# A change to a kernel

A Trainium2 kernel in raw Bass. Each change is traced through the code before it is run; then its result is given, and at the end why.

## The inputs

From the reference program:

~~~python
D_MODEL = 2048
BATCH = 1
SEQ = 512
DEPTH = 1
DEC_BATCH = 1
DEC_SEQ = 32
PAST_LEN = 512
CHUNK = 64
CONV_DIM = D_MODEL // 2
CONV_WIDTH = 31
GLA_HEADS = 4
GLA_DK = D_MODEL // 16
GLA_DV = D_MODEL // 8
GLA_RANK = 16
GLA_TAU = 16.0
QK_DIM = GLA_HEADS * GLA_DK
V_DIM = GLA_HEADS * GLA_DV
IN_COLS = 2 * CONV_DIM + 2 * QK_DIM + 2 * V_DIM + GLA_RANK
PEER_HEADS = 8
PEER_NKEYS = 128
PEER_TOPK = 16
PEER_DKEY = 256
PEER_BLOCK = 128
N_EXPERTS = PEER_NKEYS * PEER_NKEYS
LN_EPS = 1e-5
ALPHA = (2.0 * DEPTH) ** 0.25
BETA = (8.0 * DEPTH) ** -0.25
kernel_name = 'hymba_conformer_gla_peer_stream'
_drawn_inputs = setup_inputs
def setup_inputs(seed: int = 0) -> dict:
    key = jax.random.key(seed)
    ks = jax.random.split(key, 24)
    nrm = lambda i, shape, s: jax.random.normal(ks[i], shape, jnp.float32) * s
    dsc = D_MODEL ** -0.5
    w_in = jnp.concatenate([
        nrm(0, (DEPTH, D_MODEL, CONV_DIM), dsc * BETA),
        nrm(1, (DEPTH, D_MODEL, CONV_DIM), dsc),
        nrm(2, (DEPTH, D_MODEL, 2 * QK_DIM), dsc),
        nrm(3, (DEPTH, D_MODEL, V_DIM), dsc * BETA),
        nrm(4, (DEPTH, D_MODEL, V_DIM + GLA_RANK), dsc),
    ], axis=-1)
    return {
        'x_prompt': nrm(5, (BATCH, SEQ, D_MODEL), 1.0),
        'x_sample': nrm(6, (DEC_BATCH, DEC_SEQ, D_MODEL), 1.0),
        'state_conv': nrm(7, (DEPTH, DEC_BATCH, CONV_WIDTH - 1, CONV_DIM), 0.5),
        'state_gla': nrm(8, (DEPTH, DEC_BATCH, GLA_HEADS, GLA_DK, GLA_DV), 0.5),
        'w_in': w_in,
        'conv_w': nrm(9, (DEPTH, CONV_WIDTH, CONV_DIM), CONV_WIDTH ** -0.5),
        'conv_b': nrm(10, (DEPTH, CONV_DIM), 0.02),
        'conv_ln_g': 1.0 + nrm(11, (DEPTH, CONV_DIM), 0.02),
        'conv_ln_b': nrm(12, (DEPTH, CONV_DIM), 0.02),
        'gla_gate_w': nrm(13, (DEPTH, GLA_RANK, QK_DIM), GLA_RANK ** -0.5),
        'gla_gate_b': 1.0 + nrm(14, (DEPTH, QK_DIM), 0.1),
        'gla_norm_g': 1.0 + nrm(15, (DEPTH, V_DIM), 0.02),
        'w_out': nrm(16, (DEPTH, D_MODEL, D_MODEL), dsc * BETA),
        'ln1_g': 1.0 + nrm(17, (DEPTH, D_MODEL), 0.02),
        'ln1_b': nrm(18, (DEPTH, D_MODEL), 0.02),
        'peer_w_query': nrm(19, (DEPTH, D_MODEL, PEER_HEADS * PEER_DKEY), dsc),
        'peer_sub_keys': nrm(20, (DEPTH, PEER_HEADS, 2, PEER_NKEYS, PEER_DKEY // 2), (PEER_DKEY // 2) ** -0.5),
        'peer_u': nrm(21, (DEPTH, N_EXPERTS, D_MODEL), dsc),
        'peer_v': nrm(22, (DEPTH, N_EXPERTS, D_MODEL), BETA),
        'ln2_g': 1.0 + nrm(23, (DEPTH, D_MODEL), 0.02),
        'ln2_b': jax.random.normal(jax.random.fold_in(key, 99), (DEPTH, D_MODEL), jnp.float32) * 0.02,
    }
def setup_inputs(seed=0):
    import zlib
    import numpy as np
    out = dict(_drawn_inputs(seed))
    spreads = {}
    factors = {'conv_ln_g': 3.089,
     'conv_ln_b': 3.152,
     'gla_norm_g': 3.164,
     'ln2_g': 2.882,
     'ln2_b': 2.846}
    for name, (base, spread) in spreads.items():
        noise = np.random.default_rng([zlib.crc32(name.encode()), seed]).standard_normal(out[name].shape)
        drawn = base * np.exp(spread * noise) if base else spread * noise
        out[name] = __import__('jax').numpy.asarray(drawn.astype(out[name].dtype))
    for name, factor in factors.items():
        out[name] = (out[name] * factor).astype(out[name].dtype)
    return out
~~~

## The kernel

This version passes the check below. Parts that the changes do not touch are left out, as marked.

~~~python
from contextlib import ExitStack
import numpy as np
import concourse.bass as bass
from concourse import mybir
from concourse.alu_op_type import AluOpType as ALU
F32 = mybir.dt.float32
F32R = mybir.dt.float32r
BF16 = mybir.dt.bfloat16
U32 = mybir.dt.uint32
I32 = mybir.dt.int32
ACT = mybir.ActivationFunctionType
AX = mybir.AxisListType.X
P = 128
TP, TS = 512, 32
T = TP + TS
TH = T // 2
TQ = T // 4
D = 2048
KT = D // P
CONV, CW = 1024, 31
CT = CONV // P
# ... lines 22 to 24 left out
HEADS, DK, DV, RANK = 4, 128, 256, 16
# ... lines 26 to 37 left out
SLOTS = PH * TOPK
# ... lines 39 to 65 left out
class Counts:
# ... lines 67 to 74 left out
    def inc(self, ins, sem):
        ins.then_inc(sem, 1)
        self.base[sem.name] = self.base.get(sem.name, 0) + 1
    def done(self, ins, sem):
        self.inc(ins, sem)
        self.eng.wait_ge(sem, self.value(sem))
    def lag(self, ins, sem):
        self.inc(ins, sem)
# ... lines 83 to 93 left out
        self.before = dict(self.c.base)
# ... lines 95 to 104 left out
def program(nc, xT, w_in, w_f, w_out, w_q, u_t, v_t, conv_state, conv_w, conv_vec, gla_state,
            gate_w, gate_b, norm_g, ln_vec, sub_keys, ident_in, iota_in, masks_in,
            y_out, conv_p, conv_s, gla_p, gla_s, g_dram, h_dram, yf_dram, hf_dram):
    ctx = ExitStack()
    with ctx:
# ... lines 110 to 112 left out
        def sem(name):
            return ctx.enter_context(nc.semaphore(name))
        ROW = T * 4
# ... lines 116 to 124 left out
        mh = at("mh", [P, KT, T], F32R, M0)
        ml = at("ml", [P, KT, T], F32R, M1)
# ... lines 127 to 132 left out
        iota = at("iota", [P, P], F32, C0 + 1024)
        cvec = at("cvec", [P, 3, CT], F32, C0 + 1536)
        gb = at("gb", [P, HEADS], F32, C0 + 1632)
        ng = at("ng", [P, HEADS * 2], F32, C0 + 1664)
# ... lines 137 to 147 left out
        gw = at("gw", [RANK, HEADS, P], F32, S0 + 1792)
# ... lines 149 to 156 left out
        hf = at("hf", [P, CT, T], F32, M1 + CT * ROW)
# ... lines 158 to 173 left out
        tmp = [at(f"tmp{u}", [P, T], F32, S0 + 15872 + u * ROW) for u in range(2)]
# ... lines 175 to 213 left out
        s_tok = at("s_tok", [P, 1], F32, S0 + o + 5 * SLOTS * 4)
# ... lines 215 to 232 left out
        fsq = [at(f"fsq{u}", [P, T], F32, G0 + (2 + u) * ROW) for u in range(2)]
        XT = HK * TH * 4
        t1h, t1l, t2h = [at(n, [P, HK, TH], F32R, M0 + 4 * ROW + j * XT) for j, n in enumerate(("t1h", "t1l", "t2h"))]
        t2l, t4h, t4l = [at(n, [P, HK, TH], F32R, M1 + j * XT) for j, n in enumerate(("t2l", "t4h", "t4l"))]
        xt_raw = at("xt_raw", [P, HK, TH], F32, M1 + 3 * XT)
        wraw2 = at("wraw2", [P, KT, P], F32, M1 + 3 * XT)
        assert 4 * ROW + 3 * XT == KT * ROW and 4 * XT == KT * ROW
        ps = ctx.enter_context(nc.psum_tensor("ps", [P, 8, 512], F32))
        x_in = [sem(f"x_in{i}") for i in range(4)]
        consts_in, wf_in, keys_in = sem("consts_in"), sem("wf_in"), sem("sub_keys_in")
        w_in_s = [sem("w_slot0_in"), sem("w_slot1_in")]
        whi, wlo = sem("w_hi_split"), sem("w_lo_split")
        mm = sem("tile_mm_done")
        x_hi, x_lo = sem("x_hi_split"), sem("x_lo_split")
        f_mm, f_out, z_out, ones_set = sem("f_mm"), sem("f_out"), sem("z_out"), sem("ones_set")
        dve, act = sem("dve_step"), sem("act_step")
        gz_mm, soft, gz_ra, gz_rd = sem("gate_mm"), sem("softplus"), sem("gate_read_act"), sem("gate_read_dve")
        vt_mm, vt_out, kt_mm, kt_out = sem("v_turned"), sem("v_out"), sem("k_turned"), sem("k_out")
        dist_s, decay_s, qke, sc_mm, sc_out = (
            sem("distances"), sem("decays"), sem("qk_decayed"), sem("score_mm"), sem("score_out"))
        qb_s, kd_s, p_mm, p_out, o_mm, o_out, rs_mm, head_out = (
            sem("q_from_start"), sem("k_to_end"), sem("kv_mm"), sem("states"), sem("o_mm"), sem("o_out"),
            sem("rms_mm"), sem("head_done"))
        gs_in, st_out = sem("gla_state_in"), sem("gla_state_out")
        cst_in, cst_out = sem("conv_state_in"), sem("conv_state_out")
        sg_s, glu_s, yf_s, csq_s, csq_u, yf_st, cst_s, cmean_mm, stat_s, ycn_s, ysilu_s, mixh_s, mix_s, mixc_s = (
            sem("gate_sigmoid"), sem("glu_done"), sem("conv_done"), sem("conv_square"),
            sem("conv_square_used"), sem("conv_stored"),
# ... lines 261 to 267 stand in the diff
            sem("norm1_mean_mm"), sem("x2_normed"), sem("x2_scaled"), sem("x2_hi"), sem("x2_ready"),
            sem("score_pad_set"))
        inv_s, root_s = sem("inverse_variance"), sem("inverse_deviation")
        q_out, s_mm, s_out, topk_s, gd_s, ge_s, picks_s = (
            sem("q_out"), sem("key_scores"), sem("key_scores_out"), sem("head_picked"), sem("gate_diff"),
            sem("gate_exp"), sem("picks_ready"))
        zero_set, g_zero, g_ids, g_put, pk_s = (
            sem("zeros_set"), sem("g_cleared"), sem("g_indices"), sem("g_scattered"), sem("rest_packed"))
        h_st = [sem("h_stored0"), sem("h_stored1")]
        g_in = [sem(f"g_pair{q}_in") for q in range(EG // 2)]
        h_in = [sem(f"h_pair{q}_in") for q in range(EG // 2)]
        h_out, w_s, y_add = sem("gelu_out"), sem("w_pair_ready"), sem("y_added")
        xt_s, xt_hi, xt_lo = sem("x_sum"), sem("x_sum_hi"), sem("x_sum_lo")
        op_sum, op_hi, op_lo, prod = sem("operand_sum"), sem("operand_hi"), sem("operand_lo"), sem("product_done")
        part_s, blk_sum, blk_h = sem("partial_moved"), sem("block_summed"), sem("block_gelu")
        pair_in = [sem(f"pair_slot{b}_in") for b in range(3)]
        x2_st = [sem(f"x2_stored{u}") for u in range(NX)]
        acc_in = [sem(f"acc_in{j}") for j in range(4)]
        wp_s, wh_s = sem("w_pair_product"), sem("w_pair_hi")
        wp0_s, wh0_s, w0_s = sem("w_first_product"), sem("w_first_hi"), sem("w_first_ready")
        q_spread, rms_used = sem("deviation_spread"), sem("rms_used")
        n2_sq, n2_used, n2_st, n2_mm, n2_dve, n2_pool, n2_out, y_st = (
            sem("norm2_square"), sem("norm2_square_used"), sem("norm2_sums"), sem("norm2_mean_mm"),
            sem("norm2_by_dve"), sem("norm2_by_pool"), sem("norm2_out"), sem("y_stored"))
        POOL_K = range(2, KT, 3)
# ... lines 293 to 312 left out
        NZ, NCV, NO, NQ = 6 * HEADS, 2 * CT, KT, 2 * PH
        A_OUT, A_Q, A_U = NZ + NCV, NZ + NCV + NO, NZ + NCV + NO + NQ
        BLK = 10
        assert BLK * HEADS == A_OUT and 2 * HEADS == CT
        A_V = A_U + KU
        D0 = A_V
        halves = [slice(h * TH, (h + 1) * TH) for h in range(2)]
        e_state, e_sample = NPAD + TP, NPAD + TP + NPAD
        LAST = HEADS - 1
# ... lines 322 to 330 left out
        def yr(u):
            return ps[:, 4 + 2 * u:6 + 2 * u, 0:TH]
        QB = 6
        def quarter(q):
            return slice(q * TQ, (q + 1) * TQ)
# ... lines 336 to 339 left out
        def f(ap):
            return ap.bitcast(F32)
# ... lines 342 to 359 left out
        def _(sp):
# ... lines 361 to 372 left out
            for dst, src in ((ident, ident_in), (iota, iota_in), (cvec, conv_vec), (gb, gate_b), (ng, norm_g),
# ... lines 374 to 497 left out
        def _(pool):
            nc.gpsimd.memset(ones[:], 1.0).then_inc(ones_set, 1)
            def lo(n, u, freed):
# ... lines 501 to 503 left out
                for k in range(0, KT, 4):
                    part = slice(k, k + 4)
                    ins = nc.gpsimd.tensor_tensor(wl[:, u, part], wraw[:, u, part], f(wh[:, u, part]), ALU.subtract)
# ... lines 507 to 514 left out
            for c in range(CT):
                pool.wait_ge(mixh_s, c + 5)
                nc.gpsimd.tensor_tensor(ml[:, c], yf[:, c], f(mh[:, c]), ALU.subtract).then_inc(mixc_s, 1)
# ... lines 518 to 521 left out
            for k in range(KT):
                pool.wait_ge(x2h_s, k + 1)
                nc.gpsimd.tensor_tensor(xl[:, k], x2t[k % NX][:], f(xh[:, k]), ALU.subtract).then_inc(x2_s, 1)
# ... lines 525 to 539 left out
            for b in range(NB):
                to, fr = slice(b * RT, (b + 1) * RT), slice(b * XSLOTS, min(SLOTS, (b + 1) * XSLOTS))
# ... lines 542 to 568 left out
            pool.wait_ge(root_s, HEADS + 4)
            for i, k in enumerate(POOL_K):
                nc.gpsimd.tensor_tensor(acc[:, k], acc[:, k], fsum1[:], ALU.subtract).then_inc(n2_pool, 1)
# ... lines 572 to 574 left out
        def _(pe):
# ... lines 576 to 612 left out
            def quarter_sums(s, bank, j, first=True, last=True):
                for q in range(4):
                    ins = mat(ps[32 * q:32 * q + 32, bank, j * TQ:(j + 1) * TQ], ones[:, 0:32], s[:, quarter(q)],
                              start=first, stop=last)
                return ins
            def norm_mm(s1, s2, bank, wait, value, done):
# ... lines 619 to 621 left out
                for i in range(2):
                    ins = mat(yr(0)[:, i], ones[:], s1[:, halves[i]], start=True, stop=True)
                ins.then_inc(done, 1)
            def spread(dev, n, to):
                pe.wait_ge(root_s, n)
                for q in range(4):
                    ins = mat(to[:, q // 2, q % 2 * TQ:(q % 2 + 1) * TQ],
                              ident[:, 32 * q:32 * q + 1].to_broadcast([P, P]), dev, start=True, stop=True)
                ins.then_inc(q_spread, 1)
# ... lines 631 to 669 left out
            def gla(h):
# ... lines 671 to 722 left out
                pe.wait_ge(qb_s, h + 1)
                pe.wait_ge(p_out, 2 * h + 2)
                def o_ps(v, c, t0, n):
                    return ps[:, 4 + v, t0:t0 + n] if c < NC else ps[:, 6, v * TS:(v + 1) * TS]
                def o_scores(v):
                    for c, t0, n in chunks:
                        mat(o_ps(v, c, t0, n), vN[0:n, c, v * P:(v + 1) * P], scT[0:n, c, 0:n],
                            start=(c == 0 or (c == NC and v == 0)), stop=False)
                def o_states(v):
                    for c, t0, n in chunks[1:]:
                        ins = mat(o_ps(v, c, t0, n), state[:, c % NC, v * P:(v + 1) * P], qe[1][:, t0:t0 + n],
                                  start=False, stop=(c == NC - 1 or (c == NC and v == 1)))
                    return ins
                o_scores(0)
                conv_piece(h, 5)
                o_scores(1)
                o_states(0)
                conv_piece(h, 6)
                ins = o_states(1)
                ins.then_inc(o_mm, 1)
                conv_piece(h, 7)
                pe.wait_ge(o_out, h + 1)
                if h == LAST:
                    pe.wait_ge(z_out, NZ - 1)
                    quarter_sums(ke[0], 0, 0, True, False)
# ... lines 748 to 755 stand in the diff
                        ins = mat(ps[:, 4 + i, 0:TH], ones[:], ke[v][:, halves[i]], start=(v == 0), stop=(v == 1))
                ins.then_inc(rs_mm, 1)
                for i in range(8, 16):
                    if h + 1 == LAST and i == 12:
                        gates(LAST)
                    conv_piece(h, i)
            pe.wait_ge(x_lo, 4)
            pe.wait_ge(ones_set, 1)
            for c in range(2):
                for gate in range(2):
                    job(gate, n_conv(c) + gate, xh, xl, zr(gate), conv_waits(c, gate))
            for h in range(HEADS):
                if h < LAST:
                    head_job(h, 0)
                gla(h)
            def w_out_k(k):
                if k >= CT:
                    pe.wait_ge(mix_s, (k - CT) // 2 + 1)
                else:
                    pe.wait_ge(mixc_s, k + 1)
            pe.wait_ge(z_out, NZ)
            for k in range(CT, KT, 2):
# ... lines 778 to 783 stand in the diff
            for u in range(2):
                job(u, A_OUT + u, mh, ml, zr(u), [], w_out_k, ks=range(CT - 4, CT), begin=False)
            with pe.Fori(1, NO // 2) as i:
                for u in range(2):
                    job(u, i * 2 + (A_OUT + u), mh, ml, zr(u), [(r_s, i * 2 + (u - 1))])
            norm_mm(sum1, sum2, QB, rst_s, 1, rmean_mm)
            spread(tmp[1][:, 0:TQ], HEADS + 2, yr(1))
            def x2_k(k):
                pe.wait_ge(x2_s, k + 1)
            def q_job(u, n):
                job(u, n + A_Q, xh, xl, zr(u), [(q_out, n - 1)])
            def key_scores(u, n):
                pe.wait_ge(q_out, n + 1)
                if not (isinstance(n, int) and n < 2):
                    pe.wait_ge(s_out, n - 1)
                for tt, (t0, m) in enumerate(TOPK_TILES):
                    o_ps = ps[0:m, 4 + 2 * u, tt * P:tt * P + P] if tt < 4 else ps[0:m, 5 + 2 * u, 0:P]
                    key = skT[:, n] if isinstance(n, int) else skT[:, bass.ds(n, 1)].rearrange("p o c -> p (o c)")
                    ins = mat(o_ps, qT[:, u, t0:t0 + m], key, start=True, stop=True)
                ins.then_inc(s_mm, 1)
            for k in range(KT - 6):
                for u in range(2):
                    job(u, A_Q + u, xh, xl, zr(u), [(r_s, NO)], x2_k, ks=range(k, k + 1), begin=(k == 0), end=False)
            for u in range(2):
                job(u, A_Q + u, xh, xl, zr(u), [], x2_k, ks=range(KT - 6, KT), begin=False)
# ... lines 809 to 926 left out
                    ins.then_inc(y_turn, 1)
            norm_mm(fsum1, fsum2, QB, n2_st, 1, n2_mm)
            spread(fsq[1][:, 0:TQ], HEADS + 3, yr(1))
            spread(fsq[1][:, 0:TQ], HEADS + 3, zr(0))
        @block.scalar
        def _(a):
            C = Counts(a)
            go = nc.scalar.activation
            def hi(n, u, freed):
                a.wait_ge(w_in_s[u], n * 8 + (16 - 8 * u))
                if freed is not None:
                    a.wait_ge(mm, freed)
                go(wh[:, u], wraw[:, u], ACT.Copy).then_inc(whi, 1)
            a.sem_inc(h_out, 2)
            for i in range(4):
                a.wait_ge(x_in[i], 16)
                go(xh[:, 4 * i:4 * i + 4], x_raw[:, 4 * i:4 * i + 4], ACT.Copy).then_inc(x_hi, 1)
            hi(0, 0, None)
            hi(1, 1, None)
            a.wait_ge(f_mm, 1)
            go(parts(flr[:]), ps[0:RANK, 4:6, 0:TH], ACT.Copy).then_inc(f_out, 1)
            a.wait_ge(consts_in, 16 * 9)
            def root(buf, n):
                a.wait_ge(inv_s, n + 1)
                go(buf[:], buf[:], ACT.Sqrt).then_inc(root_s, 1)
# ... lines 952 to 957 stand in the diff
            a.wait_ge(x_lo, 4)
            a.dma_start(cst[:], conv_state).then_inc(cst_in, 16)
            def conv_value(c):
                n = n_conv(c)
                a.wait_ge(mm, n + 1)
                hi(n + 2, 0, None)
            def conv_gate(c):
                n, e = n_conv(c) + 1, c % 2
                a.wait_ge(mm, n + 1)
                if c >= 2:
                    a.wait_ge(yf_s, c - 1)
                go(ext[:, e, NPAD:NPAD + TH], ps[:, 2, 0:TH], ACT.Sigmoid)
                go(ext[:, e, NPAD + TH:e_state], ps[:, 3, 0:TP - TH], ACT.Sigmoid)
                go(ext[:, e, e_sample:EXT], ps[:, 3, TP - TH:TH], ACT.Sigmoid).then_inc(sg_s, 1)
                hi(n + 2, 1, None)
            def conv_square(c):
                a.wait_ge(yf_s, c + 1)
                a.dma_start(yf_dram[c], yfb[:, c % 2]).then_inc(yf_st, 16)
                if c:
                    a.wait_ge(csq_u, c)
                go(csq[:], yfb[:, c % 2], ACT.Square).then_inc(csq_s, 1)
            for c in range(2):
                conv_value(c)
                conv_gate(c)
            def evict(h, j, rounds=True):
# ... lines 983 to 986 left out
                if h and j == 2:
                    a.wait_ge(hf_st, 16 * h)
                go(parts(z[:, j]), zr(j % 2), ACT.Silu if j >= 4 else ACT.Copy,
# ... lines 990 to 996 left out
            def gla(h):
                nxt = 2 * h + 2 if h + 1 < HEADS else None
                if h:
                    a.wait_ge(head_out, h)
                    a.dma_start(hf_dram[:, 2 * h - 2:2 * h], z[:, 2:4]).then_inc(hf_st, 16)
                evict(h, 0)
                a.wait_ge(gz_mm, h + 1)
                C.done(go(parts(qe[0][:]), yr(0), ACT.Abs, bias=gb[:, h:h + 1]), gz_ra)
# ... lines 1005 to 1030 left out
                go(vN[:, 0:NC].rearrange("p (b c) v -> p b (c v)", c=2), ps[0:CH, 4:8, :], ACT.Copy).then_inc(vt_out, 1)
                a.wait_ge(vt_mm, 2 * h + 2)
                go(vN[0:TS, NC], ps[0:TS, 4, 0:DV], ACT.Copy).then_inc(vt_out, 1)
                a.wait_ge(kt_mm, h + 1)
                go(kdN[:, 0:NC].rearrange("p (b c) v -> p b (c v)", c=4), ps[0:CH, 4:6, :], ACT.Copy)
                go(kdN[0:TS, NC], ps[0:TS, 6, 0:P], ACT.Copy).then_inc(kt_out, 1)
                if nxt:
                    conv_value(nxt)
                else:
                    evict(h, 4)
                a.wait_ge(p_out, 2 * h + 2)
                a.dma_start(gla_p[:, h], state[:, NC]).then_inc(st_out, 16)
                a.dma_start(gla_s[:, h], s_new[:]).then_inc(st_out, 16)
                conv_square(2 * h + 1 if nxt else 2 * h)
                if not nxt:
                    a.dma_start(conv_p, cpo[:, 0]).then_inc(cst_out, 16)
                    a.dma_start(conv_s, cpo[:, 1]).then_inc(cst_out, 16)
                a.wait_ge(o_mm, h + 1)
                if h + 1 < HEADS:
                    gla_state_in(h + 1)
                for v in range(2):
                    go(z[:, 2 + v, 0:TP], ps[:, 4 + v, :], ACT.Copy)
                    go(ke[v][:, 0:TP], ps[:, 4 + v, :], ACT.Square)
                go(z[:, 2:4, TP:T], ps[:, 6, 0:2 * TS].rearrange("p (v t) -> p v t", v=2), ACT.Copy)
                for v in range(2):
                    ins = go(ke[v][:, TP:T], ps[:, 6, v * TS:(v + 1) * TS], ACT.Square)
                ins.then_inc(o_out, 1)
                if not nxt:
                    conv_square(CT - 1)
# ... lines 1060 to 1073 stand in the diff
                if nxt and nxt + 1 < CT - 1:
                    conv_value(nxt + 1)
# ... lines 1076 to 1088 stand in the diff
                    go(yf[:, c], yf[:, c], ACT.Silu, scale=cvec[:, 1, c:c + 1],
                       bias=cvec[:, 2, c:c + 1]).then_inc(ysilu_s, 1)
                if c:
                    a.wait_ge(ysilu_s, c)
                    go(mh[:, c - 1], yf[:, c - 1], ACT.Copy).then_inc(mixh_s, 1)
            def mix_tile(i, t0, u):
                a.wait_ge(mm, i * 2 + (t0 + u + A_OUT + 1))
                hi(i * 2 + (t0 + u + A_OUT + 2), u, None)
                a.wait_ge(r_s, i * 2 + (t0 + u + 1))
                a.wait_ge(rsq_u, i * 2 + (t0 + u + 1))
                go(sq[:], r1[:, bass.ds(i * 2 + (t0 + u), 1)].rearrange("p o t -> p (o t)"),
                   ACT.Square).then_inc(rsq_s, 1)
            with C.loop(NO // 4, {}) as i:
                for u in range(2):
                    mix_tile(i, 0, u)
                    a.wait_ge(zero_set, 1)
                    for j in range(2):
                        g = g_rows[bass.ds(i * 4 + (2 * u + j), 1)].rearrange("o j e t -> (o j) e t")
                        for e in (0, 4):
                            a.dma_start(g[:, e:e + 4], zeros[:]).then_inc(g_zero, 16)
            with C.loop(NO // 4, {}) as i:
                for u in range(2):
                    mix_tile(i, NO // 2, u)
            root_quarters(tmp[1][:, 0:TQ], HEADS + 1)
            def x2_scale(k):
# ... lines 1114 to 1116 left out
            def x2_round(k):
                a.wait_ge(x2a_s, k + 1)
                go(xh[:, k], x2t[k % NX][:], ACT.Copy).then_inc(x2h_s, 1)
# ... lines 1120 to 1127 left out
            def q_evict(u, n, hi_next):
# ... lines 1129 to 1131 left out
                go(parts(qT[:, u]), zr(u), ACT.Copy).then_inc(q_out, 1)
                if hi_next:
                    hi(n + (A_Q + 2), u, None)
            def score_evict(n, slot, first=False):
# ... lines 1136 to 1138 left out
                go(sc[:, slot, 0:4].rearrange("p q k -> p (q k)"), ps[:, 4 + 2 * (slot % 2), :], ACT.Copy)
                go(sc[0:RT, slot, 4], ps[0:RT, 5 + 2 * (slot % 2), 0:P], ACT.Copy).then_inc(s_out, 1)
# ... lines 1141 to 1161 left out
            def x_sum_hi(to, n):
                a.wait_ge(xt_s, n)
                go(to, xt_raw[:], ACT.Copy).then_inc(xt_hi, 1)
            def op_round(kind, i):
# ... lines 1166 to 1175 left out
                go(op_part(wh, q), op_src(kind, i), ACT.Copy).then_inc(op_hi, 1)
# ... lines 1177 to 1204 left out
            for i in range(NP):
# ... lines 1206 to 1208 left out
                go(hblk(i, 0, 0), bank(1), ACT.Copy).then_inc(part_s, 1)
# ... lines 1210 to 1221 left out
            for e in range(EG):
                a.wait_ge(wp0_s, e + 1)
                go(Wh[0][:, e], wt[:, e % 2], ACT.Copy).then_inc(wh0_s, 1)
                if e == 3:
                    a.wait_ge(prod, NOPS)
                    hi(A_V + 1, 1, None)
            pair_out(NP - 1)
            def w_round(g, v, q):
                a.wait_ge(wp_s, g * (EG // 2) + (EG // 2 + q + 1))
                go(Wh[v][:, 2 * q:2 * q + 2], wt[:], ACT.Copy).then_inc(wh_s, 1)
            def v_rounds(g, v, at=PROD_AT):
                for m in range(EG):
                    hi(g * EG + (A_V + m + 2), m % 2, g * KT + (A_V + 2 * m + 2))
                    if m in at:
                        w_round(g, v, at.index(m))
            v_rounds(0, 1, PROD_AT0)
            v_rounds(1, 0)
            with a.Fori(1, (NG - 2) // 2) as i:
                for v in range(2):
                    v_rounds(i * 2 + v, 1 - v)
            v_rounds(NG - 2, 1)
            for m in range(EG):
                n = (NG - 1) * EG + m
                if m + 2 < EG:
                    hi(A_V + n + 2, m % 2, A_V + 2 * n + 2)
                for k in (2 * m, 2 * m + 1):
                    a.wait_ge(y_add, AHEAD + (NG - 1) * KT + k + 1)
# ... lines 1249 to 1257 stand in the diff
                if k in POOL_K:
                    a.wait_ge(n2_pool, 2 * POOL_K.index(k) + 2)
                else:
                    a.wait_ge(n2_dve, k + 1 - len([j for j in POOL_K if j < k]))
                go(acc[:, k], acc[:, k], ACT.Identity, scale=lvec[:, 2, k:k + 1],
                   bias=lvec[:, 3, k:k + 1]).then_inc(n2_out, 1)
            a.wait_ge(y_st, 16 * (KT // 2))
            a.wait_ge(st_out, 32 * HEADS)
            a.wait_ge(cst_out, 32)
            a.wait_ge(g_zero, 16 * 2 * NG)
            for v in range(2):
                a.wait_ge(h_st[v], 32 * (NKEY // 4))
        @block.vector
        def _(v_):
            C = Counts(v_)
            tt_, ts_, stt_, cp = (nc.vector.tensor_tensor, nc.vector.tensor_scalar,
                                  nc.vector.scalar_tensor_tensor, nc.vector.tensor_copy)
            def one(ap):
                return ap.rearrange("p o t -> p (o t)")
            v_.sem_inc(y_add, AHEAD)
            C.base[y_add.name] = AHEAD
            v_.sem_inc(rsq_u, 1)
            C.base[rsq_u.name] = 1
            for i in range(4):
                s = slice(4 * i, 4 * i + 4)
                v_.wait_ge(x_hi, i + 1)
                C.inc(tt_(xl[:, s], x_raw[:, s], f(xh[:, s]), ALU.subtract), x_lo)
            v_.wait_ge(x_lo, 4)
            v_.wait_ge(f_mm, 1)
            C.done(nc.vector.memset(keep[:], 1.0), dve)
            nc.vector.memset(keep[:, 0:TP:CH], 0.0)
            nc.vector.memset(keep[:, TP:TP + 1], 0.0)
            C.done(nc.vector.memset(scT[:], 0.0), dve)
            v_.wait_ge(consts_in, 16 * 9)
            def blocks(ap, l):
# ... lines 1293 to 1298 stand in the diff
                    conv_rows(c1)
                    conv_taps(c1, 0, 4)
                v_.wait_ge(gz_ra, h + 1)
                C.done(ts_(parts(bcum[:]), yr(0), gb[:, h:h + 1], 0.0, ALU.add, ALU.min), gz_rd)
                if h < LAST:
                    conv_add_square(c1 - 1)
                    conv_rows(c1)
                    conv_taps(c1, 0, 4)
                v_.wait_ge(soft, h + 1)
                C.done(tt_(ke[0][:], bcum[:], qe[0][:], ALU.subtract), dve)
                C.done(nc.vector.tensor_tensor_scan(bcum[:], keep[:], ke[0][:], 0.0, ALU.mult, ALU.add), dve)
                def distances(l):
                    b, n, m = blocks(bcum, l)
                    d, _, _ = blocks(dist[l % 2], l)
                    mid = b[:, :, 0, m - 1:m].to_broadcast([P, n, m])
                    tt_(d[:, :, 0], mid, b[:, :, 0], ALU.subtract)
                    C.done(tt_(d[:, :, 1], b[:, :, 1], mid, ALU.subtract), dist_s)
                def take_scores(l):
                    v_.wait_ge(sc_mm, 7 * h + l + 1)
                    b = 4 + 2 * (l % 2)
                    m8 = masks[:, l:l + 1].to_broadcast([CH, NC, CH])
                    src = ps[0:CH, b, :].rearrange("p (c t) -> p c t", c=NC)
                    if l == 0:
                        C.done(tt_(scT[:, 0:NC], src, m8, ALU.mult), sc_out)
                        return
# ... lines 1324 to 1345 left out
                tt_(dist[0][:, 0:TP].rearrange("p (c t) -> p c t", c=NC),
                    end[:, :, CH - 1:CH].to_broadcast([P, NC, CH]), end, ALU.subtract)
                C.done(tt_(dist[0][:, TP:T], bcum[:, T - 1:T].to_broadcast([P, TS]), bcum[:, TP:T], ALU.subtract),
# ... lines 1349 to 1364 left out
                    conv_rows(CT - 1)
                    conv_taps(CT - 1, 0, 12)
                v_.wait_ge(p_mm, 2 * h + 1)
                v_.wait_ge(st_out, 32 * h)
                C.done(cp(state[:, 1], ps[:, 4, 0:DV]), dve)
                for c in range(1, NC):
                    e = c * CH + CH - 1
                    C.done(stt_(state[:, c + 1], state[:, c], qe[0][:, e:e + 1],
                                ps[:, 4 + c // 2, (c % 2) * DV:(c % 2 + 1) * DV], ALU.mult, ALU.add),
                           p_out if c == NC - 1 else dve)
                v_.wait_ge(gs_in, 16 * (h + 1))
                v_.wait_ge(p_mm, 2 * h + 2)
                C.done(stt_(s_new[:], state[:, 0], qe[0][:, T - 1:T], ps[:, 4, 0:DV], ALU.mult, ALU.add), p_out)
                conv_add_square(c1)
                if h == HEADS - 1:
                    conv_taps(CT - 1, 12, CW)
                    conv_end(CT - 1)
                    conv_add_square(CT - 1)
                    v_.sem_inc(cst_s, 1)
                else:
                    glu(c1 + 1)
                v_.wait_ge(rs_mm, h + 1)
                if h == LAST:
                    r = tmp[0][:, 3 * TQ:4 * TQ]
                    C.done(ts_(r, ps[:, 0, 0:TQ], 1.0 / DV, EPS, ALU.mult, ALU.add), dve)
# ... lines 1390 to 1399 stand in the diff
                    v_.wait_ge(root_s, C.base[inv_s.name])
                    for v in range(2):
                        C.done(stt_(z[:, 2 + v], z[:, 2 + v], ng[:, 2 * h + v:2 * h + v + 1], qe[0][:],
                                    ALU.mult, ALU.mult), dve)
                v_.wait_ge(z_out, 6 * h + 6)
                for v in range(2):
                    j = 2 * h + v
                    to = hf[:, j] if h == HEADS - 1 else z[:, 2 + v]
                    C.done(tt_(to, z[:, 2 + v], z[:, 4 + v], ALU.mult), head_out if v else dve)
            def glu(c):
                e = c % 2
                v_.wait_ge(mm, n_conv(c) + 1)
                v_.wait_ge(sg_s, c + 1)
                for r, src in ((slice(NPAD, NPAD + TH), ps[:, 0, 0:TH]),
                               (slice(NPAD + TH, e_state), ps[:, 1, 0:TP - TH])):
                    tt_(ext[:, e, r], src, ext[:, e, r], ALU.mult)
                r = slice(e_sample, EXT)
                C.done(tt_(ext[:, e, r], ps[:, 1, TP - TH:TH], ext[:, e, r], ALU.mult), glu_s)
            def conv_rows(c):
                e = c % 2
                C.done(cp(ext[:, e, e_state:e_sample], cst[:, c]), dve)
                cp(cpo[:, 0, c], ext[:, e, TP:TP + NPAD])
                C.done(cp(cpo[:, 1, c], ext[:, e, EXT - NPAD:EXT]), dve)
            def conv_taps(c, w0, w1):
                for w in range(w0, w1):
# ... lines 1425 to 1431 left out
                    C.lag(ins, tap_s)
            def conv_end(c):
# ... lines 1434 to 1436 left out
                v_.wait_ge(tap_s, C.value(tap_s))
# ... lines 1438 to 1440 left out
            def conv_add_square(c):
                v_.wait_ge(csq_s, c + 1)
                C.done(tt_(csum2[:], csum2[:], csq[:], ALU.add), csq_u)
            def quarter_stats(n, t, d, bank, moved):
                m, v = t[:, 0:TQ], t[:, TQ:2 * TQ]
                C.done(ts_(m, ps[:, bank, 0:TQ], 1.0 / n, None, ALU.mult), dve)
                C.done(tt_(v, m, m, ALU.mult), dve)
                C.done(stt_(d, ps[:, bank, TQ:2 * TQ], 1.0 / n, v, ALU.mult, ALU.subtract), moved)
                C.done(ts_(d, d, 0.0, EPS, ALU.max, ALU.add), dve)
                C.done(nc.vector.reciprocal(d, d), inv_s)
            def norm_stats(n, t, dev, mean, spreads):
                quarter_stats(n, t, dev[:, 0:TQ], QB, dve)
                v_.wait_ge(mean, 2)
                v_.wait_ge(q_spread, spreads)
            v_.wait_ge(cst_in, 16)
            for e in range(2):
                nc.vector.memset(ext[:, e, 0:NPAD], 0.0)
            nc.vector.memset(csum1[:], 0.0)
            C.done(nc.vector.memset(csum2[:], 0.0), dve)
            glu(0)
            for h in range(HEADS):
                if h < LAST:
                    conv_rows(2 * h)
                    conv_taps(2 * h, 0, CW // 2)
                    glu(2 * h + 1)
# ... lines 1466 to 1476 stand in the diff
                v_.wait_ge(yf_in[c // (CT // 2)], 16)
                for d in range(2):
                    y_ = parts(yf[:, c + d])
                    C.lag(stt_(y_, yr(0), -1.0 / CONV, y_, ALU.mult, ALU.add), dve)
                v_.wait_ge(dve, C.value(dve))
                for d in range(2):
                    y_ = parts(yf[:, c + d])
                    C.inc(tt_(y_, y_, yr(1), ALU.mult), ycn_s)
            v_.wait_ge(ycn_s, CT)
            v_.wait_ge(mix_s, CT // 2)
            nc.vector.memset(zeros[:], 0.0).then_inc(zero_set, 1)
            nc.vector.memset(sum1[:], 0.0)
            C.done(nc.vector.memset(sum2[:], 0.0), dve)
            with C.loop(NO // 2, {dve: 4, r_s: 2, rsq_u: 2}) as i:
                for u in range(2):
                    n = bass.ds(i * 2 + u, 1)
                    v_.wait_ge(mm, i * 2 + (A_OUT + u + 1))
                    C.done(stt_(parts(one(r1[:, n])), parts(one(f(xh[:, n]))), ALPHA, zr(u), ALU.mult, ALU.add), dve)
                    C.done(stt_(one(r1[:, n]), one(f(xl[:, n])), ALPHA, one(r1[:, n]), ALU.mult, ALU.add), r_s)
                    C.done(tt_(sum1[:], sum1[:], one(r1[:, n]), ALU.add), dve)
                    v_.wait_ge(rsq_s, i * 2 + (u + 1))
                    C.done(tt_(sum2[:], sum2[:], sq[:], ALU.add), rsq_u)
            v_.sem_inc(rst_s, 1)
            v_.wait_ge(rmean_mm, 1)
            norm_stats(D, tmp[0], tmp[1], rmean_mm, 3)
            v_.wait_ge(g_zero, 16 * 2 * NG)
            for ks in [(0,)] + [(k, k + 1) for k in range(1, KT - 1, 2)] + [(KT - 1,)]:
                for k in ks:
# ... lines 1505 to 1507 left out
                    C.inc(stt_(parts(x2t[k % NX][:]), yr(0), -1.0 / D, parts(r1[:, k]), ALU.mult, ALU.add), dve)
                for k in ks:
                    v_.wait_ge(dve, C.value(dve) - (k != ks[-1]))
                    C.inc(tt_(parts(x2t[k % NX][:]), parts(x2t[k % NX][:]), yr(1), ALU.mult), x2n_s)
# ... lines 1512 to 1529 left out
            for h in range(PH):
# ... lines 1531 to 1544 left out
                for p in range(2):
                    at_ = pabf[:, p].rearrange("p t k -> p (t k)").unsqueeze(2).to_broadcast(flat)
                    C.done(tt_(oh3, at_, iota[:, 0:16].unsqueeze(1).to_broadcast(flat), ALU.is_equal), dve)
# ... lines 1548 to 1552 left out
            C.done(tt_(g2, g2, gs_b, ALU.subtract), gd_s)
            v_.wait_ge(x2_s, KT)
            def x_sum(first, then, n):
                C.done(tt_(xt_raw[:], *first, ALU.subtract), dve)
# ... lines 1557 to 1561 left out
            def x_sum_lo(to, hi, n):
                v_.wait_ge(xt_hi, n)
                C.done(tt_(to, xt_raw[:], f(hi), ALU.subtract), xt_lo)
            def xb(a, c, h):
                return f(x_part(a, c, h))
            x_sum((xb(xh, 0, 1), xb(xh, 0, 0)), ((xb(xl, 0, 1), ALU.add), (xb(xl, 0, 0), ALU.subtract)), 1)
# ... lines 1568 to 1572 left out
            x_sum((xb(xh, 1, 1), xb(xh, 0, 1)), ((xb(xl, 1, 1), ALU.add), (xb(xl, 0, 1), ALU.subtract)), 4)
# ... lines 1574 to 1579 left out
            C.done(tt_(s_h[:], ident[:], iota[:], ALU.mult), dve)
            C.done(nc.vector.tensor_reduce(s_tok[:], s_h[:], AX, ALU.add), dve)
# ... lines 1582 to 1584 left out
            C.done(ts_(s_h[:], s_w[:], float(SD), s_tok[:], ALU.mult, ALU.add), dve)
# ... lines 1586 to 1591 left out
            C.done(ts_(r_f[:], r_f[:], float(SD), s_tok[0:RT], ALU.mult, ALU.add), dve)
# ... lines 1593 to 1604 left out
            for tt in G_TILES:
                ins = ts_(g_col[1][:, tt], g_col[0][:, tt], s_tok[:], float(TOPK_TILES[tt][0]), ALU.add, ALU.add)
# ... lines 1607 to 1610 left out
            def op_low(kind, i, n):
                v_.wait_ge(op_hi, n + 1)
                q = op_slot(kind, i)
                C.inc(tt_(op_part(wl, q), op_src(kind, i), f(op_part(wh, q)), ALU.subtract), op_lo)
            def op_low_of(kind, i):
                op_low(kind, i, n_op(kind, i))
            def sum1_of(i):
                t = 2 * i + 1
                v_.wait_ge(pair_in[t % 3], 16 * (t // 3 + 1))
                C.inc(tt_(op_temp, raw(t, 0), raw(t, 1), ALU.add), op_sum)
            def sum2_of(i):
                C.inc(tt_(op_temp, op_temp, raw(2 * i, 0), ALU.subtract), op_sum)
            def sum4_of(i):
                C.inc(tt_(raw(2 * i, 1), raw(2 * i, 1), op_temp, ALU.subtract), op_sum)
            def sum3_of(i):
                C.inc(tt_(raw(2 * i + 1, 0), raw(2 * i, 0), raw(2 * i + 1, 0), ALU.subtract), op_sum)
# ... lines 1627 to 1662 left out
            def v_lo_first(n):
                v_.wait_ge(whi, A_V + n + 1)
                C.inc(tt_(wl[:, n], wraw[:, n], f(wh[:, n]), ALU.subtract), dlo)
            def w_products(g, q):
                e = slice(2 * q, 2 * q + 2)
# ... lines 1668 to 1670 left out
                C.inc(tt_(wt[:], hg[:, e], gt[:, e], ALU.mult), wp_s)
            def w_lows(g, v, q):
                e = slice(2 * q, 2 * q + 2)
                v_.wait_ge(wh_s, g * (EG // 2) + q + 1)
                C.inc(tt_(Wl[v][:, e], wt[:], f(Wh[v][:, e]), ALU.subtract), w_s)
# ... lines 1676 to 1706 left out
            def v_lo_split(n):
                v_.wait_ge(whi, A_V + n + 1)
                v_.wait_ge(mm, A_V + 2 * n - 2)
                C.inc(tt_(wl[:, n % 2], wraw[:, n % 2], f(wh[:, n % 2]), ALU.subtract), dlo)
            def slot(s):
                if s % HB == 0:
                    v_.wait_ge(sh_in[s // HB % 2], 16 * HB * (s // HB // 2 + 1))
                    if s < SLOTS:
                        b = slice(s, s + HB)
                        C.done(tt_(s_w[:, b], s_h[:, b], s_gate[:, b], ALU.mult), dve)
                    else:
                        b = slice(s - SLOTS, s - SLOTS + HB)
# ... lines 1719 to 1721 left out
                if s in (0, SLOTS):
                    C.inc(ts_(y[:], gath[s % 3][:], w, None, ALU.mult), slot_s)
                else:
                    v_.wait_ge(slot_s, s)
                    C.inc(stt_(y[:], gath[s % 3][:], w, y[:], ALU.mult, ALU.add), slot_s)
            def w_lo(e):
                v_.wait_ge(wh0_s, e + 1)
                C.inc(tt_(Wl[0][:, e], wt[:, e % 2], f(Wh[0][:, e]), ALU.subtract), w0_s)
            for e in range(EG):
# ... lines 1731 to 1735 left out
                C.inc(tt_(wt[:, e % 2], hg[:, e], gt[:, e], ALU.mult), wp0_s)
# ... lines 1737 to 1753 left out
            for n in range((NG - 1) * EG):
# ... lines 1755 to 1758 left out
                if n > (NG - 2) * EG and m <= 4:
                    v_.wait_ge(y_turn, m)
                    a_ = acc[:, 4 * m - 4:4 * m, T - P:T]
                    C.inc(stt_(a_, a_, ALPHA, ps[:, TURN].rearrange("p (k t) -> p k t", k=4), ALU.mult, ALU.add),
# ... lines 1763 to 1781 left out
            for k in range(KT):
# ... lines 1783 to 1792 left out
                C.done(tt_(fsum2[:], fsum2[:], fsq[k % 2][:], ALU.add), n2_used)
            v_.sem_inc(n2_st, 1)
            v_.wait_ge(n2_mm, 1)
            norm_stats(D, fsq[0], fsq[1], n2_mm, 4)
            for k in range(KT):
                if k not in POOL_K:
                    a_ = parts(acc[:, k])
                    C.done(stt_(a_, yr(0), -1.0 / D, a_, ALU.mult, ALU.add), dve)
                    C.inc(tt_(a_, a_, yr(1), ALU.mult), n2_dve)
# ... lines 1802 to 1810 left out
def kernel(x_prompt, x_sample, state_conv, state_gla, w_in, conv_w, conv_b, conv_ln_g, conv_ln_b,
# ... lines 1812 to 1816 left out
    QK, V = HEADS * DK, HEADS * DV
# ... lines 1818 to 1820 left out
    for h in range(HEADS):
# ... lines 1822 to 1828 left out
    ins = {
# ... lines 1830 to 1840 left out
        "gate_w": np.ascontiguousarray(np.asarray(gla_gate_w)[0].reshape(RANK, HEADS, P)),
# ... lines 1842 to 1847 left out
        "iota": np.ascontiguousarray(np.broadcast_to(np.arange(P, dtype=np.float32), (P, P))),
        "masks": _level_masks(),
    }
    outs = {"y": (P, KT, T), "conv_p": (P, CT, NPAD), "conv_s": (P, CT, NPAD),
            "gla_p": (P, HEADS, DV), "gla_s": (P, HEADS, DV)}
# ... lines 1853 to 1868 left out
~~~

## The check

Each version is built for the chip and then run in the instruction-level simulator with its race detector on. The run must end, and the outputs must be finite and agree with the reference within bounds. A version can fail by a data race, a semaphore race, a deadlock, NaN or inf, wrong values, a read of memory that it has not written, or a refusal by the build. The simulator fills memory that was never written with NaN and refuses most reads of bytes that still belong to an earlier tile.

## Change 1, to the kernel above

~~~diff
--- before.py
+++ after.py
@@ -261,7 +261,8 @@
             sem("conv_sums"), sem("conv_mean_mm"), sem("conv_stats_moved"), sem("conv_normed"),
             sem("conv_silu"), sem("mix_hi"), sem("head_mix_ready"),
             sem("conv_mix_ready"))
-        tap_s, hf_st, hf_in = sem("conv_tap"), sem("head_stored"), sem("heads_back")
+        tap_s, hf_st, hf_in = sem("conv_tap"), sem("head_stored"), sem("first_head_back")
+        hf_rest = sem("heads_back")
         yf_in = [sem("conv_back0"), sem("conv_back1")]
         r_s, rsq_s, rsq_u, rst_s, rmean_mm, x2n_s, x2a_s, x2h_s, x2_s, sc_set = (
             sem("residual_ready"), sem("residual_square"), sem("residual_square_used"), sem("norm1_sums"),
@@ -748,8 +749,6 @@
                     quarter_sums(ke[1], 0, 0, False, True).then_inc(rs_mm, 1)
                     norm_mm(csum1, csum2, 1, cst_s, 1, cmean_mm)
                     spread(tmp[0][:, 3 * TQ:4 * TQ], HEADS, yr(1))
-                    pe.wait_ge(rms_used, 1)
-                    spread(tmp[0][:, 2 * TQ:3 * TQ], HEADS + 1, yr(1))
                     return
                 for i in range(2):
                     for v in range(2):
@@ -778,6 +777,9 @@
                 for u in range(2):
                     job(u, A_OUT + u, mh, ml, zr(u), [(stat_s, 1)], w_out_k, ks=range(k, k + 2),
                         begin=(k == CT), end=False)
+                if k == CT:
+                    pe.wait_ge(rms_used, 1)
+                    spread(tmp[0][:, 2 * TQ:3 * TQ], HEADS + 1, yr(1))
             for k in range(CT - 4):
                 for u in range(2):
                     job(u, A_OUT + u, mh, ml, zr(u), [], w_out_k, ks=range(k, k + 1), begin=False, end=False)
@@ -952,6 +954,8 @@
             def root_quarters(buf, n):
                 a.wait_ge(inv_s, n + 1)
                 go(buf, buf, ACT.Sqrt).then_inc(root_s, 1)
+            def mix_round(i):
+                go(mh[:, CT + i:CT + i + 2], hf[:, i:i + 2], ACT.Copy).then_inc(mixh_s, 1)
             def gla_state_in(h):
                 a.dma_start(state[:, 0], gla_state[:, h]).then_inc(gs_in, 16)
             gla_state_in(0)
@@ -1060,14 +1064,19 @@
                     evict(h, 5, False)
                     a.wait_ge(yf_st, 16 * CT)
                     a.wait_ge(cst_s, 1)
-                    a.dma_start(hf[:, 0:CT - 2], hf_dram).then_inc(hf_in, 16)
+                    a.dma_start(hf[:, 0:2], hf_dram[:, 0:2]).then_inc(hf_in, 16)
+                    a.dma_start(hf[:, 2:CT - 2], hf_dram[:, 2:CT - 2]).then_inc(hf_rest, 16)
+                    root_quarters(tmp[0][:, 3 * TQ:4 * TQ], h)
                     a.wait_ge(st_out, 32 * HEADS)
                     for i in range(2):
                         r = slice(i * CT // 2, (i + 1) * CT // 2)
                         a.dma_start(yf[:, r], yf_dram[r].rearrange("c p t -> p c t")).then_inc(yf_in[i], 16)
-                    root_quarters(tmp[0][:, 3 * TQ:4 * TQ], h)
+                    a.wait_ge(cst_out, 32)
+                    a.wait_ge(cmean_mm, 2)
+                    a.wait_ge(hf_in, 16)
+                    mix_round(0)
+                    root_quarters(tmp[0][:, 2 * TQ:3 * TQ], HEADS)
                     hi(n_head(h, 5) + 2, 1, None)
-                    root_quarters(tmp[0][:, 2 * TQ:3 * TQ], HEADS)
                 else:
                     conv_gate(nxt)
                     root(qe[0], h)
@@ -1076,13 +1085,11 @@
                     conv_gate(nxt + 1)
             for h in range(HEADS):
                 gla(h)
-            a.wait_ge(cst_out, 32)
-            a.wait_ge(cmean_mm, 2)
-            a.wait_ge(hf_in, 16)
-            for i in range(0, CT, 2):
+            a.wait_ge(hf_rest, 16)
+            for i in range(2, CT, 2):
                 if i == CT - 2:
                     a.wait_ge(head_out, HEADS)
-                go(mh[:, CT + i:CT + i + 2], hf[:, i:i + 2], ACT.Copy).then_inc(mixh_s, 1)
+                mix_round(i)
             for c in range(CT + 1):
                 if c < CT:
                     a.wait_ge(ycn_s, c + 1)
@@ -1249,9 +1256,9 @@
                     if k >= 2:
                         a.wait_ge(n2_used, k - 1)
                     go(fsq[k % 2][:], acc[:, k], ACT.Square).then_inc(n2_sq, 1)
+            root_quarters(fsq[1][:, 0:TQ], HEADS + 2)
             a.wait_ge(n2_mm, 2)
             go(parts(fsum1[:]), yr(0), ACT.Copy, scale=1.0 / D)
-            root_quarters(fsq[1][:, 0:TQ], HEADS + 2)
             a.wait_ge(q_spread, 5)
             go(parts(fsum2[:]), zr(0), ACT.Copy).then_inc(root_s, 1)
             for k in range(KT):
@@ -1293,6 +1300,10 @@
                 m = LEVELS[l]
                 n = (TP if m == CH // 2 else T) // (2 * m)
                 return ap[:, 0:n * 2 * m].rearrange("p (n two m) -> p n two m", two=2, m=m), n, m
+            def mix_lo(i):
+                r = slice(CT + 2 * i, CT + 2 * i + 2)
+                v_.wait_ge(mixh_s, i + 1)
+                C.inc(tt_(ml[:, r], hf[:, 2 * i:2 * i + 2], f(mh[:, r]), ALU.subtract), mix_s)
             def gla(h):
                 q, k, c1 = z[:, 0], z[:, 1], 2 * h + (h < LAST)
                 if h == LAST:
@@ -1390,10 +1401,12 @@
                     C.done(nc.vector.reciprocal(r, r), inv_s)
                     v_.wait_ge(cmean_mm, 1)
                     quarter_stats(CONV, tmp[0], tmp[0][:, 2 * TQ:3 * TQ], 1, stat_s)
+                    mix_lo(0)
                     v_.wait_ge(q_spread, 1)
                     for v in range(2):
                         C.done(stt_(parts(z[:, 2 + v]), parts(z[:, 2 + v]), ng[:, 2 * h + v:2 * h + v + 1], yr(1),
                                     ALU.mult, ALU.mult), rms_used if v else dve)
+                    mix_lo(1)
                 else:
                     C.done(ts_(parts(qe[0][:]), yr(0), 1.0 / DV, EPS, ALU.mult, ALU.add), dve)
                     C.done(nc.vector.reciprocal(qe[0][:], qe[0][:]), inv_s)
@@ -1466,11 +1479,7 @@
                     conv_taps(2 * h, CW // 2, CW)
                     conv_end(2 * h)
                 gla(h)
-            def mix_lo(i):
-                r = slice(CT + 2 * i, CT + 2 * i + 2)
-                v_.wait_ge(mixh_s, i + 1)
-                C.inc(tt_(ml[:, r], hf[:, 2 * i:2 * i + 2], f(mh[:, r]), ALU.subtract), mix_s)
-            for i in range(CT // 2):
+            for i in range(2, CT // 2):
                 mix_lo(i)
             v_.wait_ge(q_spread, 2)
             for c in range(0, CT, 2):
~~~

### Trace

**1. The hunks, in order.**
- Names: `hf_in` is now "first_head_back"; `hf_rest` is a new semaphore "heads_back".
- PE, last head: the second `spread` (tmp[0] columns 2TQ to 3TQ, `root_s` 5, into `yr(1)`, banks 6 and 7) and its `rms_used` wait leave `gla(LAST)`.
- PE, w_out loop: the same pair comes after the two jobs of `k == CT`.
- ACT: `mix_round(i)` is a new helper writing `mh[:, CT+i:CT+i+2]` from `hf`.
- ACT, last head: the `hf_dram` load is split in two, `root_quarters(3TQ)` moves up, the waits on `cst_out`, `cmean_mm` and `hf_in` plus `mix_round(0)` move into `gla(LAST)`, and `hi` moves last.
- ACT, after the heads: wait on `hf_rest`, then rounds 2, 4, 6.
- ACT, final norm: `root_quarters(fsq[1][:, 0:TQ], HEADS + 2)` moves before the `n2_mm` wait and before the copy of `yr(0)` to `fsum1`.
- DVE: `mix_lo` is defined before `gla`; `mix_lo(0)` and `mix_lo(1)` run inside the last head, 2 and 3 after it.

**2. The split load.** `hf[:, 0:2]` raises `hf_in` by 16 and `hf[:, 2:6]` raises `hf_rest` by 16, so each DMA has its own semaphore. The DRAM source was written by three stores on `hf_st`. `evict(3, 2)` waits `hf_st` for 48 ahead of the loads. Destination ordering keeps `yf_st` and `cst_s`. Both semaphores are created in the first hunk, and both are waited for at 16.

**3. Does the last head deadlock?** Values first. Heads 0 to 2 give `root_s` 3 and `inv_s` 3.
- PE: quarter sums raise `rs_mm` to 4, `norm_mm` raises `cmean_mm` (the first increment is in left-out lines, the second is `ins.then_inc(done, 1)`), `spread` waits `root_s` 4, then PE returns.
- DVE: `rs_mm` 4, reciprocal raises `inv_s` to 4, `cmean_mm` 1, `quarter_stats` raises `stat_s` and then `inv_s` to 5, and `mix_lo(0)` waits `mixh_s` 1.
- ACT: `root_quarters(…, h)` waits `inv_s` 4 and gives `root_s` 4; then `cmean_mm` 2, `hf_in`, `mix_round(0)` gives `mixh_s` 1; `root_quarters(…, HEADS)` waits `inv_s` 5 and gives `root_s` 5; then `hi`.

`cmean_mm` 2 needs no DVE step after `cst_s`, so ACT reaches `mix_round(0)` and DVE passes.
DVE then waits `q_spread` 1, which needs only `root_s` 4. `mix_lo(1)` waits `mixh_s` 2, which ACT gives after `hi` and `hf_rest`. `if i == CT - 2` keeps rounds 2 and 4 free of `head_out`, so DVE can go on to `head_out` 4, and only then is round 6 needed. No cycle is seen.

**4. The moved spread.** PE takes `k = 8`: jobs A_OUT and A_OUT+1 wait `stat_s` 1 and, through `w_out_k`, `mix_s` (8-8)//2+1 = 1 and for k = 9 also 1. `mix_lo(0)` gives it. The weights of A_OUT+1 come from `hi`, which waits on nothing later on PE in the printed lines; the Pool side is left out. Then `rms_used` 1, which DVE raises without needing the job, then `root_s` 5, then `q_spread` 2. DVE waits for that only after `mix_lo(3)`. The bank question: the open groups sit in `zr(u)`, while the spread writes 6 and 7, so its `start=True` clears no bits of theirs (first_mm clears only its own bank). DVE's read of `yr(1)` ends at `rms_used`. `tmp[0]` columns 2TQ to 3TQ have no printed writer until `norm_stats` of norm 1. This holds.

**5. Is `mh[:, 8:10]` written too early?** Formerly the first round followed `inv_s` 5; now it may overlap `quarter_stats`. That reads bank 1 and `tmp[0]`, and `tmp` is in the S0 area, `mh` at M0. The older waits `cst_out` 32 and `cmean_mm` 2 travel along with the write. The `z` multiplies could already overlap the rounds in the old order. No new conflict appears.

**6. In-place `mix_lo`.** `hf` starts at M1 + CT*ROW, which is `ml[:, CT]`, so `ml[:, 8:10]` and `hf[:, 0:2]` are the same bytes and the subtract is in place with equal patterns. ACT's read of them is ended by `mixh_s` 1. The rest of the load goes to rows 2 to 5. Pool's `mixh_s` c+5 still follows four rounds.

**7. The final norm.** Could the new order leave the ACT and DVE reads of `yr(0)` unordered? Lines:
ACT now: `root_quarters(fsq[1]…)` (waits `inv_s` 7, gives `root_s` 7), `a.wait_ge(n2_mm, 2)`, `go(parts(fsum1[:]), yr(0), …)`.
PE: `spread(fsq[1]…, HEADS + 3, yr(1))` waits `root_s` 7 and gives `q_spread` 4.
DVE: `norm_stats(D, fsq[0], fsq[1], n2_mm, 4)` waits `n2_mm` 2 and `q_spread` 4, then `stt_(a_, yr(0), …)` reads banks 4 and 5.

In the old order the copy stood before the root on ACT, so copy, `root_s` 7, spread, `q_spread` 4, DVE read was a chain. Now the copy comes after the increment that starts that chain. It raises nothing itself; the next increment on ACT is `root_s` 8, for which Pool waits and DVE does not. `n2_mm` 2 only orders both readers after PE's write.

So the ACT read of banks 4 and 5, all 128 partitions, is unordered with DVE's reads of them for k = 0, 1, 3 and on. The Trainium skill's PSUM page counts ScalarE read with VectorE read in one bank and quadrant as a collision, with wrong data for the readers. The surrounding code avoids just this: the deviation is spread twice, to `yr(1)` for DVE and to `zr(0)` for ACT, and in the gates DVE waits `gz_ra` after ACT's read of `yr(0)`.

**8. Other effects of that move.** `fsum1` is overwritten only after `n2_mm` 2, so PE's reads are over. Pool waits `root_s` 8, after the copy. `inv_s` 7 does not depend on `fsum1`, so no deadlock arises.

**9. Weighing.** The last-head reshuffle closes on its counts. The lost order between ACT's copy out of `yr(0)` and DVE's reads of the same banks is the one fault found; it is a read against a read, so it shows only if the detector treats a shared bank as a conflict. The forecast is a PSUM bank conflict in the final norm.

Verdict before the run: it fails with a data race (chance of passing: 40 in 100).

### Result

The version failed with a data race.

~~~text
PsumBankConflict: PSUM bank conflict (core 0): DVE READ(ps) and the earlier Activation READ(ps) both use PSUM bank 4, partitions 0-31, and nothing orders them: the earlier instruction is Activation instruction #1288 and engine DVE is only synchronized with Activation instructions through #1287.
Prior Instruction I-15326 : ACT Activation wait:S[norm2_mean_mm]>=2 out=[dt.float32@fsum1_158_set:[[544, 128], [1, 544]]] in=[dt.float32@ps_set+2048:[[4096, 128], [512, 2], [1, 272]], 0, 0.00048828125, 0] func=ActivationFunctionType.Copy 
Current Instruction I-22162 : DVE TensorScalarPtr wait:S[deviation_spread]>=4 out=[dt.float32@acc_154_set:[[8704, 128], [1, 544]]] in=[dt.float32@ps_set+2048:[[4096, 128], [512, 2], [1, 272]], -0.00048828125, dt.float32@acc_154_set:[[8704, 128], [1, 544]]] op0=AluOpType.mult reverse0=False op1=AluOpType.add reverse1=False apply_transpose=False is_tensor_scalar_addr=False is_scalar_tensor_tensor=True is_tensor_tensor_scan=False negate_second_output=False  update:S[dve_step]++1
~~~

## Trying a fix

Step 7 found it. Activation #1288 is the `fsum1` copy, #1287 the root that now precedes it; the DVE instruction waiting `deviation_spread` 4 therefore shares bank 4 unordered. The copy must signal DVE itself: a seventeenth `n2_sq` increment keeps the root early.

~~~diff
--- before.py
+++ after.py
@@ -1259,5 +1259,5 @@
             root_quarters(fsq[1][:, 0:TQ], HEADS + 2)
             a.wait_ge(n2_mm, 2)
-            go(parts(fsum1[:]), yr(0), ACT.Copy, scale=1.0 / D)
+            go(parts(fsum1[:]), yr(0), ACT.Copy, scale=1.0 / D).then_inc(n2_sq, 1)
             a.wait_ge(q_spread, 5)
             go(parts(fsum2[:]), zr(0), ACT.Copy).then_inc(root_s, 1)
@@ -1804,4 +1804,5 @@
             v_.wait_ge(n2_mm, 1)
             norm_stats(D, fsq[0], fsq[1], n2_mm, 4)
+            v_.wait_ge(n2_sq, KT + 1)
             for k in range(KT):
                 if k not in POOL_K:
~~~

The sixteen squares raise `n2_sq` to KT, so KT + 1 needs the copy. The wait stands before DVE's first `yr(0)` read, and the copy needs only `n2_mm` 2, so no cycle forms. The extra increment follows the squares on ACT. The risk is a left-out user of `n2_sq`, or a later fault that the conflict hid; the earlier phases likely ran clean before this report. Chance of passing: 90 in 100.

The patched version passed the check.

The pass confirms that the added `n2_sq` increment and DVE's wait for KT + 1 close the conflict; the patched version was not run on a chip. It cures the fault and adds only the missing order. The early root and the rest of the change stay. DVE's first `yr(0)` read now waits for ACT's copy, so those two reads can no longer overlap. The count of sixteen squares rests on `EG`, set in a left-out line. The try says that the copy needs only `n2_mm` 2, but on ACT it also stands behind `root_quarters`, which waits for `inv_s` 7. DVE raises `inv_s` to 7 inside `norm_stats`, ahead of the new wait, so there is still no cycle. Nor must the signal come from the copy itself: a DVE wait for `root_s` 8, which ACT raises after the copy and Pool already waits for, would also order the reads.

## Why change 1 failed

The rule that decides the case is in the Trainium skill's PSUM page: ScalarE and VectorE may not touch one bank and quadrant at once, reads against reads included. A chain of increments and waits protects a read only when it starts at or after that read. Before the change the copy stood ahead of `root_quarters` on ACT, so the root's increment covered it on the way through PE's spread to DVE.

A chip would be exposed too: by that page an overlap raises `PSUM_COLLISION` and colliding readers mostly get wrong data. Whether the two reads meet in time on a chip was not tried.

The trace in hindsight. The forecast was right, with the true cause. Step 7 decided it: `inv_s` 7, `root_s` 7 and 8, `q_spread` 4 and banks 4 and 5 all recount.

Step 4 says "no printed writer until `norm_stats` of norm 1". That call writes `tmp[0]` columns 0 to 2TQ and `tmp[1]` columns 0 to TQ, not `tmp[0]` columns 2TQ to 3TQ; the conclusion there stands. Step 8's "`inv_s` 7 does not depend on `fsum1`" is true only of ACT's copy into `fsum1`: `quarter_stats` works on the sums in bank `QB`, for which PE runs `norm_mm(fsum1, fsum2, QB, n2_st, 1, n2_mm)`; that there is no deadlock still holds.

The result settles step 9's doubt: two reads of one bank do count as a conflict. Steps 2, 3 and 4 lean in part on left-out lines (where `evict(3, 2)` is called, the first `cmean_mm` increment, Pool's weight split). The patched version keeps the last-head moves of steps 2 to 6 and the early root of step 7, and passed.

To carry over. When an instruction that increments a semaphore is moved ahead of an unsignalled PSUM read on the same engine, check whether that increment was what ordered the read before another engine's access to the same bank, reads included.
